# A change to a kernel

A Trainium2 kernel in Tile. Each change is traced through the code before it is run; then its result is given, and at the end why.

## The inputs

From the reference program:

~~~python
D_MODEL = 1024
BATCH = 1
SEQ = 256
DEPTH = 2
HEAD_DIM = 64
GDN_WIDTH = 3 * D_MODEL // 8
CONV_WIDTH = D_MODEL // 4
FOX_WIDTH = D_MODEL - GDN_WIDTH - CONV_WIDTH
MIX_WIDTH = GDN_WIDTH + CONV_WIDTH + FOX_WIDTH
GDN_HEADS = GDN_WIDTH // HEAD_DIM
FOX_HEADS = FOX_WIDTH // HEAD_DIM
GDN_SHORT_CONV = 4
GDN_CHUNK = 64
CONV_KERNEL = 31
FOX_BLOCK = 128
FFN_DENSE = ((8 * D_MODEL // 3 + 127) // 128) * 128
N_EXPERTS = 8
TOP_K = 2
FFN_EXPERT = 7 * D_MODEL // 2
MOE_BLOCK = 128
N_DENSE = (DEPTH + 1) // 2
N_MOE = DEPTH // 2
DEEPNORM_ALPHA = (2 * DEPTH) ** 0.25
DEEPNORM_BETA = (8 * DEPTH) ** -0.25
LN_EPS = 1e-5
NORM_EPS = 1e-6
IN_SIZES = (GDN_WIDTH, GDN_WIDTH, GDN_WIDTH, GDN_HEADS, GDN_HEADS, GDN_WIDTH,
            2 * CONV_WIDTH,
            FOX_WIDTH, FOX_WIDTH, FOX_WIDTH, FOX_HEADS)
IN_COLS = sum(IN_SIZES)
CHUNK = 64
WINDOW = 128
WIN_CHUNKS = WINDOW // CHUNK
BAND = (WIN_CHUNKS + 1) * CHUNK
ATTN_WIDTH = D_MODEL // 2
LRU_WIDTH = D_MODEL
def setup_inputs(seed=0):
    out = dict(first_inputs(seed))
    for name, value in second_inputs(seed + 1).items():
        if name != "x":
            out[name + "_2"] = value
    return out
def setup_inputs(seed=0):
    import zlib
    import numpy as np
    out = dict(_drawn_inputs(seed))
    spreads = {}
    factors = {'gdn_norm_w': 3.478,
     'cnv_dw_b': 3.565,
     'cnv_ln_g': 3.551,
     'cnv_ln_b': 7.442,
     'gate_bias_2': 3.543,
     'attn_sinks_2': 23.894,
     'lru_ba_2': 8.0,
     'lru_bx_2': 4.388,
     'mem_norm_2': 8.0,
     'conv_b_2': 2.873,
     'ffn2_norm_2': 4.315}
    for name, (base, spread) in spreads.items():
        noise = np.random.default_rng([zlib.crc32(name.encode()), seed]).standard_normal(out[name].shape)
        drawn = base * np.exp(spread * noise) if base else spread * noise
        out[name] = jnp.asarray(drawn.astype(out[name].dtype))
    for name, factor in factors.items():
        out[name] = (out[name] * factor).astype(out[name].dtype)
    return out
~~~

## The kernel

This version passes the check below. Parts that the changes do not touch are left out, as marked.

~~~python
import math
from contextlib import ExitStack
import numpy as np
import concourse.bass as bass
import concourse.tile as tile
from concourse import mybir
F32 = mybir.dt.float32
F32R = mybir.dt.float32r
BF16 = mybir.dt.bfloat16
I32 = mybir.dt.int32
AF = mybir.ActivationFunctionType
ALU = mybir.AluOpType
AX = mybir.AxisListType
PSUM = bass.MemoryType.PSUM
T = 256
D = 1024
KD = 8
FF = 2816
KF = 22
FE = 3584
NE = 8
ALPHA = 4.0 ** 0.25
CH = 2048
NEG = -1.0e30
LEVELS = (16, 32)
# ... lines 26 to 28 left out
    same = (j // 64) == (c // 64)
# ... lines 30 to 73 left out
C_OFF, C_ARR = _consts()
C_N = C_OFF["mL"][0]
C_F = (C_ARR.shape[1] - C_N) // 128
MASKS = ("mL", "mA", "mC") + tuple(f"M{b}" for b in LEVELS) + tuple(f"M_same{b}" for b in LEVELS + (64,))
def _cols(v):
    return np.ascontiguousarray(np.asarray(v).reshape(-1, 128).T)
def _params(inp):
    cols, rows = {}, {}
# ... lines 82 to 102 left out
def _pack(d, axis):
    offs, arrs, o = {}, [], 0
    for k, v in d.items():
        n = v.shape[-1]
        offs[k] = (o, n)
        arrs.append(v)
        o += n
    return offs, np.ascontiguousarray(np.concatenate(arrs, axis))
_SHAPES = {
# ... lines 112 to 123 left out
P_N, R_N = _pa.shape[1], _ra.shape[0]
SMALL = {
# ... lines 126 to 128 left out
STREAM = {
# ... lines 130 to 133 left out
RAW = 4
NG2 = 12
CS = 1024
FIRST = 768
NHL = 4
LATE = 1
MORE = 2
AHEAD = 3
FILL = (10, 21, 0, 0, 0)
NU = {'br': 32, 'm': 16, 'w': 18}
PSB = {'mm': 3, 'sm': 2, 'fx': 2, 'st': 1}
QPERM = [0, 4, 1, 5, 2, 6, 3, 7]
class K:
    def __init__(self, tc, nc, a, ctx):
        self.tc, self.nc, self.a, self.ctx = tc, nc, a, ctx
        self.log = {s: [] for s in STREAM}
        self.pos = {s: 0 for s in STREAM}
        self.cur = None
        ep = lambda **kw: ctx.enter_context(tc.tile_pool(**kw))
        self.base = ep(name="base", bufs=1)
        self.wp = ep(name="wp", bufs=1)
        self.pm = ep(name="pm", bufs=1, space=PSUM)
        self.ph = None
        self.more, self.nraw = 0, 0
        self.lazy, self.nlazy, self.pin = None, 0, False
    def act(self, out, in_, func, bias=0.0, scale=1.0, **kw):
        if func == AF.Copy:
            return self.nc.scalar.activation(out, in_, func, scale=scale, **kw)
        return self.nc.scalar.activation(out, in_, func, bias=bias, scale=scale, **kw)
    def tt(self, out, a, b, op):
        return self.nc.vector.tensor_tensor(out=out, in0=a, in1=b, op=op)
    def ts(self, out, a, s1, op0, s2=None, op1=None):
        if op1 is None:
            return self.nc.vector.tensor_scalar(out=out, in0=a, scalar1=s1, scalar2=None, op0=op0)
        return self.nc.vector.tensor_scalar(out=out, in0=a, scalar1=s1, scalar2=s2, op0=op0, op1=op1)
    def stt(self, out, a, s, b, op0, op1):
        return self.nc.vector.scalar_tensor_tensor(out=out, in0=a, scalar=s, in1=b, op0=op0, op1=op1)
    def mm(self, out, l, r, start, stop, **kw):
        return self.nc.tensor.matmul(out, lhsT=l, rhs=r, start=start, stop=stop, skip_group_check=True, **kw)
    def mm3(self, out, lp, rp, start, stop):
        (lh, ll), (rh, rl) = lp, rp
        self.mm(out, lh, rh, start, False)
        self.mm(out, lh, rl, False, False)
        self.mm(out, ll, rh, False, stop)
    def tr(self, out, in_):
        n = in_.shape[0]
        return self.nc.tensor.transpose(out, in_, self.c("ident")[:n, :n])
    def split(self, h, l, src, scale=None):
        if scale is None:
            self.act(h, src, AF.Copy)
            self.tt(l, src, h.bitcast(F32), ALU.subtract)
        else:
            self.act(h, src, AF.Copy, scale=scale)
            self.stt(l, src, scale, h.bitcast(F32), ALU.mult, ALU.subtract)
    def c(self, n):
        o, w = C_OFF[n]
        return self.cst[:, o:o + w]
    def p(self, n, i=None):
        o, w = P_OFF[n]
        return self.pc[:, o:o + w] if i is None else self.pc[:, o + i:o + i + 1]
    def r(self, n):
        o, w = R_OFF[n]
        return self.pr[:, o:o + w]
    def setup(self):
        nc, a = self.nc, self.a
        self.pc = self.base.tile([128, P_N], F32, name="pc")
        self.pr = self.base.tile([128, R_N], F32, name="pr")
        self.cst = self.base.tile([128, C_N], F32, name="cst")
        self.wrt = self.base.tile([128, KD, NE], F32, name="wrt")
        self.ready, self.done, self.once = 0, False, False
    def setup2(self):
# ... lines 205 to 217 left out
        t = self.base.tile([128, len(MASKS), 128], BF16, name="mkb")
        nc.gpsimd.tensor_copy(out=t, in_=f[:, :len(MASKS)])
        self.masks = {n: t[:, i] for i, n in enumerate(MASKS)}
        sel = self.base.tile([128, 512], F32R, name="selt")
# ... lines 222 to 224 left out
    def setup3(self):
# ... lines 226 to 232 left out
        self.identb = self.base.tile([128, 128], BF16, name="identb")
        keep(nc.vector.tensor_copy(out=self.identb, in_=self.c("ident")))
        w = lambda n, m: self.base.tile([128, m], F32, name=n)
# ... lines 236 to 255 left out
    def run_pieces(self, st, pieces, pre=None):
        i = 0
        while i < len(pieces):
# ... lines 259 to 264 left out
            while i < j:
# ... lines 266 to 269 left out
                hi = self.wp.tile([128, CS], F32R, name="hi", tag="hi", bufs=NHL)
                lo = self.wp.tile([128, CS], F32R, name="lo", tag="lo", bufs=NHL)
# ... lines 272 to 282 left out
    def raw(self):
        if self.more:
            self.nraw += 1
            if self.nraw % (RAW + self.more) == 0 or self.nraw % (RAW + self.more) > RAW:
                return self.ph.tile([128, CH], F32, name="raw2", tag="raw2", bufs=self.more)
        return self.wp.tile([128, CH], F32, name="raw", tag="raw", bufs=RAW)
    def load_chunk(self, st, pieces, n):
        off = self.pos[st]
        self.pos[st] += 128 * n
        self.log[st].append((tuple(pieces), off, n))
        raw = self.raw()
        src = self.a[st][off:off + 128 * n].rearrange("(p n) -> p n", p=128)
        self.nc.sync.dma_start(out=raw[:, :n], in_=src)
        return raw
    def bank(self, tag="mm", shape=(2, 256), dt=F32):
        return self.pm.tile([128] + list(shape), dt, name="ps_" + tag, tag=tag, bufs=PSB[tag])
    def sb(self, shape, name, dt=F32, bufs=1):
        return self.ph.tile([128] + list(shape), dt, name=name, tag=name, bufs=bufs)
    def projS(self, st, groups, K_, rhs, evict, korder=None, hook=None, pre=None):
        order = korder or list(range(K_))
        pieces = [(n, ix, k * 128, c0, 128) for g in groups for k in order for (n, ix, c0) in g]
        it = self.run_pieces(st, pieces, pre)
        i0 = 0
        self.pin = self.lazy is not None
        for g in groups:
            banks = [self.bank('mm' if j < PSB['mm'] else 'fx') for j in range((len(g) + 1) // 2)]
            for n, k in enumerate(order):
                rp = rhs(k)
                for j in range(len(g)):
                    _, lp = next(it)
                    self.mm3(banks[j // 2][:, j % 2], lp, rp, start=(n == 0 and (j % 2 == 0)), stop=(n == K_ - 1))
            self.pin, self.lazy = False, None
            if hook:
                hook()
            for j in range(0, len(g), 2):
                n = min(2, len(g) - j)
                evict(i0 + j, n, banks[j // 2][:, :n])
            i0 += len(g)
    def projM(self, st, name, idx, col0, w, K_, lhs, evict):
        pieces = [(name, idx, k * 128, col0, w) for k in range(K_)]
        it = self.run_pieces(st, pieces)
        banks = [self.bank(shape=(512,)) for _ in range(2)]
        for k in range(K_):
            lh, ll = lhs(k)
            _, rp = next(it)
            for t in range(2):
                s = slice(t * 128, t * 128 + 128)
                self.mm3(banks[t][:, :w], (lh[:, s], ll[:, s]), rp, start=(k == 0), stop=(k == K_ - 1))
        for t in range(2):
            evict(t, banks[t][:, :w])
    def stats(self, n, mean):
        st = self.bank("st", shape=(2, 2))
        keep = {}
        def mms(c, src, start, stop):
            for t in range(2):
                self.mm(st[:, t, c:c + 1], src[:, t * 128:t * 128 + 128], self.c("one"), start=start and t == 0, stop=stop)
        def add(c, z):
            late, last = c >= max(1, n - LATE), c == n - 1
            if mean:
# ... lines 342 to 347 left out
                else:
                    acc = keep.get('za')
                    if acc is None:
                        acc = keep['za'] = self.base.tile([128, T], F32, name="sz", tag="sz", bufs=1)
                    self.tt(acc, keep['z'], z, ALU.add)
                    keep['z'] = acc
            if c == 0:
                keep['q'] = self.base.tile([128, T], F32, name="sq", tag="sq", bufs=1)
# ... lines 356 to 366 left out
    def rstd(self, var, name):
        o = self.small([2], name + "_r")
        self.nc.gpsimd.tensor_tensor(out=o, in0=var, in1=self.c("mhalf"), op=ALU.pow)
        return o
    def small(self, shape, name, dt=F32, bufs=2):
        return self.base.tile([128] + list(shape), dt, name=name, tag=name, bufs=bufs)
# ... lines 373 to 388 left out
    def rms_finish(self, st, n=D):
        v = self.small([2], "rms_v")
        self.ts(v, st[:, :2, 1], 1.0 / n, ALU.mult, 1e-6, ALU.add)
        r = self.rstd(v, "rms")
        b = self.bank("sm", shape=(T,))
        for t in range(2):
            self.mm(b[:, t * 128:t * 128 + 128], r[:, t:t + 1].to_broadcast([128, 128]), self.c("ident"),
                    start=(t == 0), stop=True)
        R = self.small([T], "R", bufs=2)
        self.act(R, b, AF.Copy)
        return R, r
    def new_x(self, name):
        return self.base.tile([128, KD, T], F32, name=name, tag="xz", bufs=2)
    def new_hl(self):
        h = self.base.tile([128, KD, T], F32R, name="xh", tag="xh", bufs=1)
        l = self.base.tile([128, KD, T], F32R, name="xl", tag="xl", bufs=1)
        return h, l
    def tmp(self, name="tmp", shape=(T,), dt=F32):
        return self.base.tile([128] + list(shape), dt, name=name, tag="tmp", bufs=8)
    def xhl(self, k):
        while self.lazy and self.nlazy < min(KD, k + AHEAD):
            self.lazy(self.nlazy)
            self.nlazy += 1
        return self.xh[:, k], self.xl[:, k]
    def phase(self):
        return self.tc.tile_pool(name="phase", bufs=1)
    def ffn(self, st, n1, n3, n2, idx, evict, rms=None):
        box = {}
        h = self.ph.tile([128, KF, T], F32R, name="ffh", tag="ffh", bufs=1)
        l = self.ph.tile([128, KF, T], F32R, name="ffl", tag="ffl", bufs=1)
        def ev(i, n, ps):
            f = i // 2
            R = box.get('R')
            if R is not None:
                ab = self.sb([2, T], "ffab", bufs=3)
                self.tt(ab, ps, R[:, None, :].to_broadcast([128, 2, T]), ALU.mult)
            else:
                ab = ps
            s = self.tmp("ffs")
            self.act(s, ab[:, 0], AF.Silu)
            self.tt(s, s, ab[:, 1], ALU.mult)
            self.split(h[:, f], l[:, f], s)
        def rhs(k):
            pair = self.xhl(k)
            if rms and k == KD - 1 and not box:
                box['R'] = rms()
            return pair
# ... lines 436 to 441 left out
    def resid_ln(self):
        z = self.new_x("z")
        st, add = self.stats(KD, True)
        x = self.x
        def ev(c0, n, ps):
            for i in range(n):
                c = c0 + i
                self.stt(z[:, c], x[:, c], ALPHA, ps[:, i], ALU.mult, ALU.add)
                add(c, z[:, c])
        return z, st, ev
# ... lines 452 to 454 left out
        st, add = self.stats(KD, False) if gain else (None, None)
        def chunk(c):
            t1 = self.tmp()
            self.tt(t1, z[:, c], b[:, 0], ALU.mult)
            self.tt(t1, t1, b[:, 1], ALU.add)
            self.act(x[:, c], t1, AF.Identity, bias=self.p(bname, c), scale=self.p(gname, c))
            if hl:
                self.split(h[:, c], l[:, c], x[:, c], self.p(gain, c) if gain else None)
            if gain:
                add(c, x[:, c])
# ... lines 465 to 467 left out
    def ffn_block1(self, l):
        with self.phase() as self.ph:
            z, st, ev = self.resid_ln()
            self.ffn('s1', 'ffn_w1', 'ffn_w3', 'ffn_w2', l, ev)
            b = self.ln_finish(st, D, 1e-5)
            self.ln_apply(z, b, f"ln_ffn_g{l}", f"ln_ffn_b{l}")
    def resid_rms(self, scale, gain):
        z = self.new_x("z")
        st, add = self.stats(KD, False)
        x = self.x
        h, l = self.new_hl() if gain else (None, None)
        def ev(c0, n, ps):
            for i in range(n):
                c = c0 + i
                self.stt(z[:, c], ps[:, i], scale, x[:, c], ALU.mult, ALU.add)
                add(c, z[:, c])
                if gain:
                    self.split(h[:, c], l[:, c], z[:, c], self.p(gain, c))
        return z, st, h, l, ev
    def softmax_T(self, segs, sink=None, scale=1.0):
        ns = len(segs)
        m = self.small([2], "fmx", bufs=4)
        sm = self.small([2], "fsum", bufs=4)
        pp = self.ph.tile([128, 2, T], F32, name="fp", tag="fp", bufs=2)
        for j, (s, n) in enumerate(segs):
            self.nc.vector.tensor_reduce(out=m[:, j:j + 1], in_=s, axis=AX.X, op=ALU.max, negate=sink is None)
        if sink is not None:
            self.ts(m[:, :ns], m[:, :ns], sink, ALU.max, -1.0, ALU.mult)
        elif scale != 1.0:
            self.ts(m[:, :ns], m[:, :ns], scale, ALU.mult)
        for j, (s, n) in enumerate(segs):
            self.act(pp[:, j, :n], s, AF.Exp, bias=m[:, j:j + 1], scale=scale, accum_out=sm[:, j:j + 1])
        if sink is not None:
            es = self.small([2], "fes", bufs=4)
            self.act(es[:, :ns], m[:, :ns], AF.Exp, bias=sink)
            self.tt(sm[:, :ns], sm[:, :ns], es[:, :ns], ALU.add)
        self.nc.vector.reciprocal(sm[:, :ns], sm[:, :ns])
        pt = self.bank("fx", shape=(4, 128))
        i = 0
        for j, (s, n) in enumerate(segs):
            self.ts(pp[:, j, :n], pp[:, j, :n], sm[:, j:j + 1], ALU.mult)
            for kt in range(n // 128):
                self.tr(pt[:, i], pp[:, j, kt * 128:kt * 128 + 128])
                i += 1
        sT = self.ph.tile([128, 4, 128], F32, name="fpT", tag="fpT", bufs=3)
        self.act(sT[:, :i], pt[:, :i], AF.Copy)
        out, i = [], 0
        for s, n in segs:
            out.append(sT[:, i:i + n // 128])
            i += n // 128
        return out
    def mixer1(self, l, first=False):
        with self.phase() as self.ph:
            self._mixer1(l, first)
    def _mixer1(self, l, first):
        nc = self.nc
        x = self.x
        W = 'w_in'
        n0 = dict(q=0, k=384, v=768, gate=1164, ga=1548, gb=1804, fq=2060, fk=2444, fv=2828)
        cols = lambda n, m: [(W, l, n0[n] + i * 128) for i in range(m)]
# ... lines 528 to 532 left out
        G = self.sb([5, T], "G")
        def ev_qkv(i0, n, ps):
            for j in range(n):
                i = i0 + j
                if i < 2:
                    self.act(gl[:, i], ps[:, j], AF.Tanh, scale=0.5)
                    continue
                i -= 2
                acc = self.tmp("cacc")
                self.act(acc, ps[:, j], AF.Copy, scale=self.p(f"gcw{l}", i * 4 + 3))
                for s in (1, 2, 3):
                    self.stt(acc[:, s:], ps[:, j, :T - s], self.p(f"gcw{l}", i * 4 + 3 - s), acc[:, s:], ALU.mult, ALU.add)
                self.act(qkv[i // 3][:, i % 3], acc, AF.Silu)
        cl = cols('gb', 2) + cols('q', 9)
# ... lines 547 to 554 left out
        def ev_v(t, ps):
            self.act(fv[:, t], ps[:, :384], AF.Copy)
            self.tt(a1[:, t], ps[:, 384:402], self.r(f"sbias{l}"), ALU.add)
# ... lines 558 to 583 left out
        g, lnb, logf = val[:, :, 0:6], val[:, :, 6:12], val[:, :, 12:18]
        def ev_rest(i0, n, ps):
            for j in range(n):
                i = i0 + j
                if i < 2:
                    self.stt(uu[:, i], gl[:, i], 1.0, ps[:, j], ALU.add, ALU.mult)
                elif i < 5:
                    self.act(fq[:, i - 2], ps[:, j], AF.Copy, scale=0.125)
                elif i < 8:
                    self.act(fk[:, i - 5], ps[:, j], AF.Copy)
                else:
                    self.act(G[:, i - 8], ps[:, j], AF.Copy)
# ... lines 596 to 598 left out
        cl = cols('fq', 3) + cols('fk', 3) + cols('gate', 3)
# ... lines 600 to 618 left out
    def g1(self, name):
        return self.ph.tile([128, 3, 128], F32, name=name, tag="g1", bufs=6)
    def g2(self, name, shape=(3, T)):
        return self.ph.tile([128] + list(shape), F32, name=name, tag="g2", bufs=NG2)
    def rows_r(self, src, ps_rows):
        n = src.shape[2]
        rx = self.ph.tile([128, 2, 128], F32, name="rx", tag="rx", bufs=1)
        self.nc.gpsimd.memset(rx, 0.0)
        hi = rx[:, :, 0:n]
        hr = self.small([2, 12], "rxh", F32R, bufs=1)
        self.act(hr[:, :, :n], src, AF.Copy)
        self.nc.vector.tensor_copy(out=hi, in_=hr[:, :, :n].bitcast(F32))
        self.tt(rx[:, :, 32:32 + n], src, hi, ALU.subtract)
        for t in range(2):
            self.tr(ps_rows[:, t], rx[:, t])
    def gdn_squares(self, qkv):
        ss = self.bank("sm", shape=(2, 12))
        for i in range(6):
            sq = self.tmp("zq")
            self.act(sq, qkv[i // 3][:, i % 3], AF.Square)
            for t in range(2):
                self.mm(ss[:, t, 2 * i:2 * i + 2], sq[:, t * 128:t * 128 + 128], self.c("hsel"),
                        start=(i == 0 and t == 0), stop=True)
        return ss
    def gdn(self, l, qkv, lr, g, lnb, fill):
        nc = self.nc
        q, k, v = qkv
        H = lambda i, par: 2 * i + par
# ... lines 647 to 662 left out
        rows = self.ph.tile([128, T], F32R, name="rows", tag="rows", bufs=1)
        self.act(rows, rp.rearrange("p t c -> p (t c)"), AF.Copy)
        def decay(kind, mask, bias):
            out = [self.g2(f"dec{t}", (2, 3, 128)) for t in range(2)]
            for i in range(3):
# ... lines 668 to 678 left out
        def gram(dec, other):
            for t in range(2):
                s = slice(t * 128, t * 128 + 128)
                for par in range(2):
                    hp = slice(par * 64, par * 64 + 64)
                    pg = self.bank("sm", shape=(3, 128))
                    for i in range(3):
                        self.mm(pg[:, i], k[hp, i, s], other[hp, i, s], start=True, stop=True)
                    self.tt(dec[t][:, par], pg, dec[t][:, par], ALU.mult)
            return dec
        L = gram(decay(0, "mL", rL), k)
# ... lines 690 to 712 left out
        dl = self.ph.tile([128, 12, 16], F32, name="dl", tag="dl", bufs=1)
# ... lines 714 to 718 left out
        xt = self.ph.tile([128, 12, 16], F32, name="xt16", tag="xt16", bufs=1)
        nc.vector.tensor_copy(out=xt, in_=d16)
        prod = self.ph.tile([128, 12 * 16], F32, name="xpr", tag="xpr", bufs=1)
        for i0 in range(0, 16, 2):
            dd = self.ph.tile([128, 2, 192], F32, name="dd", tag="dd", bufs=2)
# ... lines 724 to 735 left out
        X = [self.g2("X", (6, 128)) for _ in range(2)]
        XT = [self.g2("XT", (6, 128)) for _ in range(2)]
        def expand(t, n, b):
            r = 128 // b
            self.tt(XT[t].rearrange("p m (r j) -> p m r j", r=r), n[:, :, None, :].to_broadcast([128, 6, r, b]),
                    self.masks[f"M_same{b}"].rearrange("p (r j) -> p r j", r=r)[:, None].to_broadcast([128, 6, r, b]),
                    ALU.mult)
        for b in LEVELS:
            for t in range(2):
                A = At[t]
# ... lines 746 to 754 left out
                for m in range(6):
                    self.mm(pz[:, m], A[:, m], xc[t][:, m], start=(m == 0), stop=True)
                z = self.tmp("zc", (6, b))
                self.act(z, pz, AF.Copy)
                pd = self.bank("sm", shape=(6, b))
# ... lines 760 to 762 left out
                n = self.ph.tile([128, 6, 2 * b], F32, name="xc", tag=f"xc{b}", bufs=2)
                self.act(n[:, :, 0:b], xc[t], AF.Copy, scale=self.c(f"up{b}"))
                self.stt(n[:, :, b:2 * b], xc[t], self.c(f"low{b}"), pd, ALU.mult, ALU.subtract)
                xc[t] = n
                expand(t, n, 2 * b)
# ... lines 768 to 770 left out
        for i in range(3):
            pe = self.bank("sm", shape=(T,))
            self.mm(pe, self.selq[:, i], rows, start=True, stop=True)
            ee = self.tmp("ee")
            self.act(ee, pe, AF.Exp)
            self.tt(qg[:, i], q[:, i], ee, ALU.mult)
# ... lines 777 to 802 left out
        S = [None]
        for c in range(1, 4):
            s = self.g1("S")
            nc.gpsimd.memset(s, 0.0)
            S.append(s)
        for c in range(4):
            t, half = divmod(c, 2)
# ... lines 810 to 817 left out
            if c < 3:
# ... lines 819 to 821 left out
                for a in range(2):
# ... lines 823 to 825 left out
                    else:
                        for i in range(3):
                            self.stt(S[c + 1][d, i, d], S[c][d, i, d], eg[d, i, c:c + 1], p2[d, i, d], ALU.mult, ALU.add)
            if half == 1:
                po = self.bank("sm", shape=(3, 128))
# ... lines 831 to 840 left out
    def gdn_out(self, l, oS, G, mh, ml):
        og = self.g2("og")
        for i in range(3):
            self.stt(og[:, i], oS[:, i], self.gnm[l][:, i:i + 1], G[:, i], ALU.mult, ALU.mult)
        for t in range(2):
            s = slice(t * 128, t * 128 + 128)
# ... lines 847 to 862 left out
    def conv_taps(self, l, uu):
        acc = self.cv = self.ph.tile([128, 2, T], F32, name="cvacc", tag="cv", bufs=1)
        w = lambda i, j: self.cdw[l][:, i * 31 + j:i * 31 + j + 1]
        for i in range(2):
            self.ts(acc[:, i], uu[:, i], w(i, 30), ALU.mult, self.p(f"cnv_dw_b{l}", i), ALU.add)
        yield
        for s in range(1, 31):
            for i in range(2):
                self.stt(acc[:, i, s:], uu[:, i, :T - s], w(i, 30 - s), acc[:, i, s:], ALU.mult, ALU.add)
            yield
    def conv_norm(self, l, G):
        acc = self.cv
        st, add = self.stats(2, True)
        for i in range(2):
            add(i, acc[:, i])
        b = self.ln_finish(st, 256, 1e-5)
        for i in range(2):
            t1 = self.tmp()
            self.tt(t1, acc[:, i], b[:, 0], ALU.mult)
            self.tt(t1, t1, b[:, 1], ALU.add)
            self.act(G[:, 3 + i], t1, AF.Identity, bias=self.p(f"cnv_ln_b{l}", i), scale=self.p(f"cnv_ln_g{l}", i))
    def fox(self, l, fq, fk, fv, logf, mh, ml):
        pc = self.bank("fx", shape=(2, 6))
        self.mm(pc[:, 0], self.c("triU"), logf[:, 0], start=True, stop=True)
        self.mm(pc[:, 1], self.c("one").to_broadcast([128, 128]), logf[:, 0], start=False, stop=False)
        self.mm(pc[:, 1], self.c("triU"), logf[:, 1], start=False, stop=True)
        cc = self.small([2, 6], "fcc", bufs=1)
        self.act(cc, pc, AF.Copy)
        pr = self.bank("fx", shape=(2, 128))
        self.rows_r(cc, pr)
        cr = self.ph.tile([128, T], F32R, name="cr", tag="cr", bufs=1)
        self.act(cr, pr.rearrange("p t c -> p (t c)"), AF.Copy)
        for i in range(3):
            PT = []
            for par in range(2):
# ... lines 898 to 901 left out
                for t, a, n in ((0, 0, 128), (1, 256, 256)):
# ... lines 903 to 908 left out
                    self.mm(ps[:, a:a + n], fq[hp, i, qt], fk[hp, i, :n], start=False, stop=True)
                    segs.append((ps[:, a:a + n], n))
                PT.append(self.softmax_T(segs))
            po = self.bank("fx", shape=(T,))
            for par in range(2):
                h = 2 * i + par
# ... lines 915 to 919 left out
    def moe(self, l):
        with self.phase() as self.ph:
            self.more, self.nraw = MORE, 0
            st = self._moe(l)
            self.more = 0
            return st
    def router_weights(self, l):
        sm = lambda sh, n: self.small(sh, n, bufs=1)
# ... lines 928 to 939 left out
        self.trib = self.base.tile([128, 2, 128], BF16, name="trib")
        self.nc.gpsimd.tensor_copy(out=self.trib[:, 0], in_=self.c("triS"))
        self.nc.gpsimd.memset(self.trib[:, 1], 1.0)
        ps = self.bank("sm", shape=(2, NE))
# ... lines 944 to 946 left out
    def resid_moe(self):
        z = self.new_x("z")
        x = self.x
        st = self.bank("st", shape=(2, 12))
        zt = [self.g2("zt", (4, 128)) for _ in range(2)]
        pt, keep = [None, None], {}
        def add(c):
# ... lines 954 to 961 left out
            if c == 0:
                keep['q'] = self.base.tile([128, T], F32, name="sq", tag="sq", bufs=1)
                self.act(keep['q'], z[:, c], AF.Square)
                return
            zq = self.tmp("zq")
            self.act(zq, z[:, c], AF.Square)
            if c < KD - LATE:
# ... lines 969 to 973 left out
        def ev(c0, n, ps):
            for c in range(c0, c0 + n):
                self.stt(z[:, c], x[:, c], ALPHA, ps[:, c - c0], ALU.mult, ALU.add)
                add(c)
        return z, (st, zt, pt), ev
    def route(self, z, st, zt, pt):
# ... lines 980 to 983 left out
        self.tt(v, m, m, ALU.mult)
        self.stt(v, st[:, :, 0], 1.0 / D, v, ALU.mult, ALU.subtract)
        self.ts(v, v, 0.0, ALU.max, 1e-5, ALU.add)
        r = self.rstd(v, "ln")
        mr = self.small([2], "ln_mr")
        self.stt(mr, m, -1.0, r, ALU.mult, ALU.mult)
        lg, wt = self.small([2, NE], "lg"), self.small([2, NE], "lgw")
        for t in range(2):
            self.stt(wt[:, t], self.rws[:, 0], mr[:, t:t + 1], self.rws[:, 1], ALU.mult, ALU.add)
            self.stt(lg[:, t], st[:, t, 2:2 + NE], r[:, t:t + 1], wt[:, t], ALU.mult, ALU.add)
        pair = lambda w, ax: (w[:, :, :, None] if ax else w[:, :, None, :]).to_broadcast([128, 2, NE, NE])
        gt, eq = self.small([2, NE, NE], "rgt", bufs=1), self.small([2, NE, NE], "req", bufs=1)
# ... lines 996 to 1003 left out
        self.ts(sel, place, 1.5, ALU.is_lt)
        rp = self.bank("fx", shape=(3, NE))
        for j, i, t in ((0, 0, 0), (1, 1, 0), (1, 0, 1), (2, 1, 0), (2, 1, 1)):
            self.mm(rp[:, j], self.trib[:, i], sel[:, t], start=(j == 0), stop=True)
# ... lines 1008 to 1013 left out
        for t in range(2):
            x0, hi = self.g2("x32", (4, 128)), part(xth, t, 0)
            self.act(hi, zt[t], AF.Identity, bias=mr[:, t:t + 1], scale=r[:, t:t + 1])
            self.act(x0, zt[t], AF.Identity, bias=mr[:, t:t + 1], scale=r[:, t:t + 1])
            self.tt(part(xtl, t, 0), x0, hi.bitcast(F32), ALU.subtract)
        for t in range(2):
            hi = part(xth, t, 1)
            self.act(hi, pt[t], AF.Identity, bias=mr[:, t:t + 1], scale=r[:, t:t + 1])
            self.tt(part(xtl, t, 1), x1[t], hi.bitcast(F32), ALU.subtract)
        rank = self.small([2, NE], "rank")
        self.stt(rank, rp[:, 0:2], 1.0, sel, ALU.add, ALU.mult)
        self.ts(rank, rank, -1.0, ALU.add)
        def rest():
# ... lines 1027 to 1042 left out
        def rest2():
            b = self.bank("st")
            for i, col in enumerate((r, mr)):
                for t in range(2):
                    self.mm(b[:, i, t * 128:t * 128 + 128], col[:, t:t + 1].to_broadcast([128, 128]), self.c("ident"),
                            start=(i == 0 and t == 0), stop=True)
            acc = self.new_x("acc")
            for c in range(KD):
                self.tt(acc[:, c], z[:, c], b[:, 0], ALU.mult)
                self.tt(acc[:, c], acc[:, c], b[:, 1], ALU.add)
            return acc
        def rest3(acc):
            for c in range(KD):
                self.act(acc[:, c], acc[:, c], AF.Identity, bias=self.ag[:, 1, c:c + 1], scale=self.ag[:, 0, c:c + 1])
        tok = lambda w: w.rearrange("p t c b a -> p t (c b) a")
        return tok(xth), tok(xtl), rank, rest, rest2, rest3
# ... lines 1059 to 1062 left out
        def gates():
            box['gate'], box['cnti'] = rest()
            return box['gate']
        def sums(n):
            if n == 0:
                box['acc'] = rest2()
            else:
                rest3(box['acc'])
            return box['acc']
# ... lines 1072 to 1082 left out
        st, add = self.stats(KD, True)
# ... lines 1084 to 1087 left out
    def _experts(self, l, xth, xtl, rank, gates, sums, tile_):
        nc = self.nc
        NB = FE // 512
# ... lines 1091 to 1095 left out
        def prep(e0):
            oh = self.ph.tile([128, 2, 2, 128], F32R, name="oh", tag="oh", bufs=2)
# ... lines 1098 to 1100 left out
            h = self.ph.tile([128, KD, 2, 128], F32R, name="xgh", tag="xgh", bufs=2)
            lo = self.ph.tile([128, KD, 2, 128], F32R, name="xgl", tag="xgl", bufs=2)
            for c in range(KD):
# ... lines 1104 to 1109 left out
                x32 = self.ph.tile([128, 2, 128], F32, name="xg32", tag="xg32", bufs=2)
                g, b = self.p(f"ln_mix_g{l}", c), self.p(f"ln_mix_b{l}", c)
                if e0 or c % 2:
                    self.act(x32, ps, AF.Identity, bias=b, scale=g)
                    self.act(h[:, c], x32, AF.Copy)
                else:
                    self.ts(x32, ps, g, ALU.mult, b, ALU.add)
                    self.act(h[:, c], ps, AF.Identity, bias=b, scale=g)
                self.tt(lo[:, c], x32, h[:, c].bitcast(F32), ALU.subtract)
            if e0 == 0:
                st['gate'] = gates()
            gate = st['gate']
            oht = self.ph.tile([128, 2, 2, 128], F32R, name="oht", tag="oht", bufs=2)
# ... lines 1123 to 1136 left out
        def up(e, fb):
# ... lines 1138 to 1145 left out
            s = self.ph.tile([128, 4, 128], F32, name="es", tag="es", bufs=2)
# ... lines 1147 to 1150 left out
        def down(e, fb, s):
# ... lines 1152 to 1154 left out
            hh = self.ph.tile([128, 4, 128], F32R, name="hh", tag="hh", bufs=2)
            hl = self.ph.tile([128, 4, 128], F32R, name="hl", tag="hl", bufs=2)
            self.split(hh, hl, pt)
            if fb == 0:
                st['y'] = [self.pm.tile([128, 512], F32, name=f"py{i}", tag="fx", bufs=PSB["fx"]) for i in range(2)]
# ... lines 1160 to 1166 left out
            if fb == NB - 1:
                oht, gs = xg[e][2:]
                yh = self.ph.tile([128, KD, 128], F32R, name="yh", tag="yh", bufs=1)
                yl = self.ph.tile([128, KD, 128], F32R, name="yl", tag="yl", bufs=1)
# ... lines 1171 to 1194 left out
    def u(self, tag, name, dt=F32, shape=(T,)):
        return self.ph.tile([128] + list(shape), dt, name=name, tag=tag, bufs=NU[tag])
    def ffn_block2(self, n, l, st, gain):
        with self.phase() as self.ph:
            z, st2, h, lo, ev = None, None, None, None, None
            box = {}
            def evict(c0, n_, ps):
                if not box:
                    box['r'] = self.resid_rms(0.5, gain)
                box['r'][4](c0, n_, ps)
            self.ffn('s2', f"{n}_w_gate_2", f"{n}_w_up_2", f"{n}_w_down_2", l, evict, lambda: self.rms_finish(st)[0])
            z, st2, h, lo, _ = box['r']
            self.x, self.xh, self.xl = z, h, lo
            return st2
    def mem_kv(self, l):
        mt = self.raw().rearrange("p (k t) -> p k t", k=KD)
        self.nc.sync.dma_start(out=mt, in_=self.a['mem'])
        st, add = self.stats(KD, False)
        for c in range(KD):
            add(c, mt[:, c])
        R, r = self.rms_finish(st)
# ... lines 1216 to 1219 left out
        W = 'w_mem_kv_2'
        km = [self.u("w", "km") for _ in range(4)]
        vm = [[self.u("w", "vm") for _ in range(2)] for _ in range(2)]
        def ev_k(i0, n, ps):
            for j in range(n):
                self.tt(km[i0 + j], ps[:, j], R, ALU.mult)
        def ev_v(t, ps):
            for i in range(2):
                self.act(vm[t][i], ps[:, i * T:i * T + T], AF.Copy, scale=r[:, t:t + 1])
        pr = lambda k: (mh[k], ml[k])
        self.projS('s2', [[(W, l, i * 128) for i in range(4)]], KD, pr, ev_k)
        self.projM('s2', W, l, 512, 512, KD, pr, ev_v)
        return km, vm
    def mixer2(self, l, st):
        with self.phase() as self.ph:
            return self._mixer2(l, st)
    def _mixer2(self, l, st):
        nc = self.nc
        W = 'w_in_2'
        R, r = self.rms_finish(st)
        Rb = lambda n: R[:, None, :].to_broadcast([128, n, T])
        o = dict(q=0, k=512, v=640, xr=768, yr=1792, cq=2816, g=3328)
        cols = lambda n, m: [(W, l, o[n] + i * 128) for i in range(m)]
        xr = self.new_x("xr")
        def lru_in(i0, n, ps):
            for j in range(n):
                i = i0 + j
                raw = self.tmp("xraw")
                self.tt(raw, ps[:, j], R, ALU.mult)
                self.act(xr[:, i], raw, AF.Identity, scale=self.p(f"cw2{l}", i * 4 + 3), bias=self.p(f"conv_b_2{l}", i))
                for s in (1, 2, 3):
                    self.stt(xr[:, i, s:], raw[:, :T - s], self.p(f"cw2{l}", i * 4 + 3 - s), xr[:, i, s:],
                             ALU.mult, ALU.add)
        cl = cols('xr', KD)
        self.projS('s2', [cl[:6], cl[6:]], KD, self.xhl, lru_in)
        lw = self.lru_load(l)
        A2 = self.raw().rearrange("p (k t) -> p k t", k=KD)
        aa = [self.u("w", "aa") for _ in range(KD)]
        gi = []
        for i in range(KD):
            ps = self.bank("sm")
            for j in range(2):
                self.mm(ps[:, j], lw[i][:, j], xr[:, i], start=(j == 0), stop=True)
            rr = self.tmp("rr")
            gi.append(self.u("m", "gi"))
            self.act(rr, ps[:, 0], AF.Tanh, scale=0.5, bias=self.hb["lru_ba"][l][:, i:i + 1])
            self.act(gi[i], ps[:, 1], AF.Tanh, scale=0.5, bias=self.hb["lru_bx"][l][:, i:i + 1])
            s8 = self.lsp[l][:, i:i + 1]
            self.act(aa[i], rr, AF.Exp, scale=s8, bias=s8)
            a2 = self.tmp("a2")
            self.act(a2, aa[i], AF.Square)
            self.ts(A2[:, i], a2, 1.0, ALU.min)
            self.stt(gi[i], gi[i], 1.0, xr[:, i], ALU.add, ALU.mult)
        self.act(A2, A2, AF.Sqrt, scale=-0.25, bias=self.c("quart"))
        nc.gpsimd.memset(A2[:, :, 0:1], 0.5)
        for i in range(KD):
            self.tt(gi[i], gi[i], A2[:, i], ALU.mult)
            nc.vector.tensor_tensor_scan(out=aa[i], data0=aa[i], data1=gi[i], initial=0.0, op0=ALU.mult, op1=ALU.add)
        hr = aa
        yr = self.new_x("yr")
        cl = cols('yr', KD)
        def ev_y(i0, n, ps):
            self.tt(yr[:, i0:i0 + n], ps, Rb(n), ALU.mult)
        self.projS('s2', [cl[i:i + 2] for i in range(0, KD, 2)], KD, self.xhl, ev_y)
        self.act(yr, yr, AF.Gelu_apprx_tanh)
        lh = [self.u("br", "lh", F32R) for _ in range(KD)]
        ll = [self.u("br", "ll", F32R) for _ in range(KD)]
        for i in range(KD):
            self.tt(hr[i], hr[i], yr[:, i], ALU.mult)
            self.split(lh[i], ll[i], hr[i])
        qs = [self.u("w", "qs") for _ in range(4)]
        kT = self.u("w", "k2")
        vt = self.u("w", "v2", shape=(2, 128))
        def ev_q(i0, n, ps):
            for j in range(n):
                i = i0 + j
                if i < 4:
                    self.stt(qs[i], ps[:, j], 0.125, R, ALU.mult, ALU.mult)
                else:
                    self.tt(kT, ps[:, j], R, ALU.mult)
        cl = cols('q', 5)
        self.projS('s2', [cl[0:2], cl[2:4], cl[4:5]], KD, self.xhl, ev_q)
        self.projM('s2', W, l, o['v'], 128, KD, self.xhl, lambda t, ps: self.act(vt[:, t], ps, AF.Copy, scale=r[:, t:t + 1]))
        oh = [self.u("br", "oh", F32R) for _ in range(4)]
        ol = [self.u("br", "ol", F32R) for _ in range(4)]
        dist = self.c("dist")
        for i in range(4):
            PT = []
            for kv in range(2):
                hp = slice(kv * 64, kv * 64 + 64)
                h = i + 4 * kv
                slope = 2.0 ** (-8.0 * (h + 1) / 8)
                ps = self.bank("fx", shape=(384,))
                ss = self.ph.tile([128, 384], F32, name="ss", tag="ss", bufs=2)
                for t, a, n in ((0, 0, 128), (1, 128, 256)):
                    self.mm(ps[:, a:a + n], qs[i][hp, t * 128:t * 128 + 128], kT[hp, :n], start=True, stop=True)
                self.stt(ss, dist, -slope, ps, ALU.mult, ALU.add)
                PT.append(self.softmax_T([(ss[:, :128], 128), (ss[:, 128:], 256)], sink=self.r(f"sinks{l}")[:, h:h + 1]))
            po = self.bank("fx", shape=(T,))
            for kv in range(2):
                for t in range(2):
                    for kt in range(t + 1):
                        self.mm(po[kv * 64:kv * 64 + 64, t * 128:t * 128 + 128], vt[:, kt, kv * 64:kv * 64 + 64],
                                PT[kv][t][:, kt], start=(kt == 0), stop=(kt == t))
            self.split(oh[i], ol[i], po)
        cl = cols('cq', 4)
        cq = [self.u("w", "cq") for _ in range(4)]
        def ev_c(i0, n, ps):
            for j in range(n):
                self.tt(cq[i0 + j], ps[:, j], R, ALU.mult)
        self.projS('s2', [cl[0:2], cl[2:4]], KD, self.xhl, ev_c)
        km, vm = self.mem_kv(l)
        mh = [self.u("br", "mah", F32R) for _ in range(4)]
        ml = [self.u("br", "mal", F32R) for _ in range(4)]
        for i in range(4):
            ps = self.bank("fx", shape=(2, T))
            for t in range(2):
                self.mm(ps[:, t], cq[i][:, t * 128:t * 128 + 128], km[i], start=True, stop=True)
            PT = self.softmax_T([(ps[:, t], T) for t in range(2)], scale=128.0 ** -0.5)
            po = self.bank("fx", shape=(T,))
            for t in range(2):
                for kt in range(2):
                    self.mm(po[:, t * 128:t * 128 + 128], vm[kt][i // 2][:, i % 2 * 128:i % 2 * 128 + 128], PT[t][:, kt],
                            start=(kt == 0), stop=(kt == 1))
            self.split(mh[i], ml[i], po)
        gates = {}
        def ev_g(c):
            def ev(i, n, ps):
                gg = self.u("w", "gg")
                self.tt(gg, ps[:, 0], R, ALU.mult)
                self.act(gg, gg, AF.Tanh, scale=0.5, bias=self.hb["gate_bias"][l][:, i * KD + c:i * KD + c + 1])
                gates[c, i] = gg
            return ev
# ... lines 1353 to 1355 left out
        def merge(c):
            br = (('w_attn_out_2', 4, oh, ol), ('w_mem_out_2', 4, mh, ml), ('w_lru_out_2', 8, lh, ll))
            first = None
            for b, (n, K_, h_, l_) in zip((0, 2, 1), br):
                g = gates[c, b]
                def ev(i, n_, ps):
                    self.stt(g, g, 1.0, ps[:, 0], ALU.add, ALU.mult)
                self.projS('s2', [[(n, l, c * 128)]], K_, lambda k: (h_[k], l_[k]), ev)
                if first is None:
                    first = g
# ... lines 1366 to 1368 left out
        NG = 5
        for c in range(NG):
            self.projS('s2', gcol(c), KD, self.xhl, ev_g(c))
        for c in range(KD):
            merge(c)
            if c + NG < KD:
                self.projS('s2', gcol(c + NG), KD, self.xhl, ev_g(c + NG))
        z, st2, h, lo, ev = self.resid_rms(1.0, f"ffn2_norm_2{l}")
        groups = [[('w_out_2', l, c * 128) for c in range(0, 4)]] + [[('w_out_2', l, c * 128)] for c in range(4, 8)]
        self.projS('s2', groups, KD, lambda k: (gh[k], gl[k]), ev)
        self.x, self.xh, self.xl = z, h, lo
        return st2
    def load_x(self, ap):
        x = self.x = self.new_x("x")
        self.nc.sync.dma_start(out=x[:, :2], in_=ap[:, :2])
    def load_rest(self):
        self.nc.sync.dma_start(out=self.x[:, 2:], in_=self.a['x'][:, 2:])
    def split_x(self, gain=None):
        self.xh, self.xl = self.new_hl()
        for c in range(KD):
            self.split(self.xh[:, c], self.xl[:, c], self.x[:, c], self.p(gain, c) if gain else None)
    def x_stats(self):
        st, add = self.stats(KD, False)
        for c in range(KD):
            add(c, self.x[:, c])
        return st
    def final(self, st, out):
        R, _ = self.rms_finish(st)
        y = self.new_x("y")
        for c in range(KD):
            self.stt(y[:, c], self.x[:, c], self.p("final_norm", c), R, ALU.mult, ALU.mult)
            self.nc.sync.dma_start(out=out[:, c], in_=y[:, c])
    def lru_load(self, l):
        nc = self.nc
        w = [self.u("m", "lruw", shape=(2, 128)) for _ in range(KD)]
        for t in w:
            nc.gpsimd.memset(t, 0.0)
        for j in range(2):
            for i0 in (0, 4):
                c = self.u("m", "lruc", shape=(4, 64))
                nc.sync.dma_start(out=c, in_=self.a['lru'][l, j, :, i0:i0 + 4])
                for i in range(4):
                    for a in range(2):
                        s = slice(a * 64, a * 64 + 64)
                        nc.gpsimd.tensor_copy(out=w[i0 + i][s, j, s], in_=c[s, i])
        return w
    def run(self, out):
        self.load_x(self.a['x'])
        self.setup()
        self.mixer1(0, True)
        self.ffn_block1(0)
        self.mixer1(1)
        st = self.moe(1)
        for l in range(2):
            st = self.ffn_block2('ffn1', l, st, f"mix_norm_2{l}")
            st = self.mixer2(l, st)
            st = self.ffn_block2('ffn2', l, st, "ffn1_norm_21" if l == 0 else None)
        self.final(st, out)
# ... lines 1427 to 1442 left out
def _stream(inp, log, size):
    out = np.empty((size,), np.float32)
    cache = {}
    for pieces, off, n in log:
        dst = out[off:off + 128 * n].reshape(128, n)
        o = 0
        for name, idx, row, col, w in pieces:
            if (name, idx) not in cache:
                cache[name, idx] = _weight(inp, name, idx)
            dst[:, o:o + w] = cache[name, idx][row:row + 128, col:col + w]
            o += w
    return out
def _smalls(inp):
    g = lambda n: np.asarray(inp[n])
    tl = lambda m: np.ascontiguousarray(m.T.reshape(KD, 128, T).transpose(1, 0, 2))
    cols, rows = _params(inp)
    lru = np.stack([g('lru_wa_2'), g('lru_wx_2')], 1)
    return {
        'x': tl(g('x')[0]), 'mem': tl(g('mem_2')[0]), 'cst': C_ARR, 'pc': _pack(cols, 1)[1],
        'pr': _pack(rows, 0)[1][None, :],
        'wrt': np.ascontiguousarray(g('moe_router')[0].reshape(KD, 128, NE).transpose(1, 0, 2)),
        'lru': np.ascontiguousarray(lru.reshape(2, 2, 8, 2, 64, 64).transpose(0, 1, 3, 4, 2, 5)).reshape(2, 2, 128, 8, 64),
    }
def _build(nc, tc_cls, main):
    a = {}
    for n, s in SMALL.items():
        a[n] = nc.dram_tensor("in_" + n, list(s), F32, kind="ExternalInput").ap()
    for n, s in STREAM.items():
        a[n] = nc.dram_tensor("in_" + n, [s], F32, kind="ExternalInput").ap()
    out = nc.dram_tensor("out_0", [128, KD, T], F32, kind="ExternalOutput").ap()
    with tc_cls(nc) as tc:
        with ExitStack() as ctx:
            k = K(tc, nc, a, ctx)
            main(k, out)
    return k
def kernel(**inputs):
    import concourse.bacc as _bacc
    import concourse.tile as _tile
    from concourse.bass_utils import run_bass_kernel_spmd as _run
    nc = _bacc.Bacc("TRN2", target_bir_lowering=False, num_devices=1)
    k = _build(nc, _tile.TileContext, lambda k, out: k.run(out))
    arrays = {"in_" + n: v for n, v in _smalls(inputs).items()}
    for n, s in STREAM.items():
        arrays["in_" + n] = _stream(inputs, k.log[n], s)
    r = _run(nc, [arrays], core_ids=[0])
    y = r.results[0]["out_0"]
    return np.ascontiguousarray(y.transpose(2, 1, 0).reshape(T, D))[None]
~~~

## The check

Each version is built for the chip and then run in the instruction-level simulator with its race detector on. The run must end, and the outputs must be finite and agree with the reference within bounds. A version can fail by a data race, a semaphore race, a deadlock, NaN or inf, wrong values, a read of memory that it has not written, or a refusal by the build. The simulator fills memory that was never written with NaN and refuses most reads of bytes that still belong to an earlier tile. Tile gives a tile its slot at its first write; tiles of one tag take their slots in the order in which the code first writes them, while other ready work may be reordered; a deadlock over slots is found when the kernel is built. The race detector takes semaphore waits and drains, with what follows from them, as order. Queue order serves between TensorE's matmuls and transposes, except in the row-tile case below; on another engine it does not order a compute instruction's write after an earlier compute instruction's read, whatever the distance. It also counts as data races, when nothing orders them, two engines on one PSUM bank and 32-partition quadrant, reads included; two matmuls from different row tiles of one tiling mode into one bank and quadrant; and two Pool instructions in which different Q7 cores both read or both write the same 16 partitions, the cores being counted from each operand's start partition. A wait on an engine's compute instruction covers its earlier compute instructions. Most reads of SBUF or PSUM bytes last written under another tensor's name are refused, padding included.

## Change 1, to the kernel above

~~~diff
--- before.py
+++ after.py
@@ -1241,27 +1241,24 @@
         o = dict(q=0, k=512, v=640, xr=768, yr=1792, cq=2816, g=3328)
         cols = lambda n, m: [(W, l, o[n] + i * 128) for i in range(m)]
         xr = self.new_x("xr")
+        gi = [self.u("m", "gi") for _ in range(KD)]
         def lru_in(i0, n, ps):
             for j in range(n):
-                i = i0 + j
-                raw = self.tmp("xraw")
-                self.tt(raw, ps[:, j], R, ALU.mult)
-                self.act(xr[:, i], raw, AF.Identity, scale=self.p(f"cw2{l}", i * 4 + 3), bias=self.p(f"conv_b_2{l}", i))
-                for s in (1, 2, 3):
-                    self.stt(xr[:, i, s:], raw[:, :T - s], self.p(f"cw2{l}", i * 4 + 3 - s), xr[:, i, s:],
-                             ALU.mult, ALU.add)
+                self.tt(gi[i0 + j], ps[:, j], R, ALU.mult)
         cl = cols('xr', KD)
         self.projS('s2', [cl[:6], cl[6:]], KD, self.xhl, lru_in)
         lw = self.lru_load(l)
         A2 = self.raw().rearrange("p (k t) -> p k t", k=KD)
         aa = [self.u("w", "aa") for _ in range(KD)]
-        gi = []
-        for i in range(KD):
+        def lru(i):
+            raw = gi[i]
+            self.act(xr[:, i], raw, AF.Identity, scale=self.p(f"cw2{l}", i * 4 + 3), bias=self.p(f"conv_b_2{l}", i))
+            for s in (1, 2, 3):
+                self.stt(xr[:, i, s:], raw[:, :T - s], self.p(f"cw2{l}", i * 4 + 3 - s), xr[:, i, s:], ALU.mult, ALU.add)
             ps = self.bank("sm")
             for j in range(2):
                 self.mm(ps[:, j], lw[i][:, j], xr[:, i], start=(j == 0), stop=True)
             rr = self.tmp("rr")
-            gi.append(self.u("m", "gi"))
             self.act(rr, ps[:, 0], AF.Tanh, scale=0.5, bias=self.hb["lru_ba"][l][:, i:i + 1])
             self.act(gi[i], ps[:, 1], AF.Tanh, scale=0.5, bias=self.hb["lru_bx"][l][:, i:i + 1])
             s8 = self.lsp[l][:, i:i + 1]
@@ -1270,17 +1267,19 @@
             self.act(a2, aa[i], AF.Square)
             self.ts(A2[:, i], a2, 1.0, ALU.min)
             self.stt(gi[i], gi[i], 1.0, xr[:, i], ALU.add, ALU.mult)
+        yr = self.new_x("yr")
+        cl = cols('yr', KD)
+        def ev_y(i0, n, ps):
+            self.tt(yr[:, i0:i0 + n], ps, Rb(n), ALU.mult)
+        step = iter(range(KD))
+        self.projS('s2', [cl[i:i + 2] for i in range(0, KD, 2)], KD, self.xhl, ev_y,
+                   hook=lambda: [lru(next(step)) for _ in range(2)])
         self.act(A2, A2, AF.Sqrt, scale=-0.25, bias=self.c("quart"))
         nc.gpsimd.memset(A2[:, :, 0:1], 0.5)
         for i in range(KD):
             self.tt(gi[i], gi[i], A2[:, i], ALU.mult)
             nc.vector.tensor_tensor_scan(out=aa[i], data0=aa[i], data1=gi[i], initial=0.0, op0=ALU.mult, op1=ALU.add)
         hr = aa
-        yr = self.new_x("yr")
-        cl = cols('yr', KD)
-        def ev_y(i0, n, ps):
-            self.tt(yr[:, i0:i0 + n], ps, Rb(n), ALU.mult)
-        self.projS('s2', [cl[i:i + 2] for i in range(0, KD, 2)], KD, self.xhl, ev_y)
         self.act(yr, yr, AF.Gelu_apprx_tanh)
         lh = [self.u("br", "lh", F32R) for _ in range(KD)]
         ll = [self.u("br", "ll", F32R) for _ in range(KD)]
@@ -1309,7 +1308,7 @@
                 hp = slice(kv * 64, kv * 64 + 64)
                 h = i + 4 * kv
                 slope = 2.0 ** (-8.0 * (h + 1) / 8)
-                ps = self.bank("fx", shape=(384,))
+                ps = self.bank("sm", shape=(384,))
                 ss = self.ph.tile([128, 384], F32, name="ss", tag="ss", bufs=2)
                 for t, a, n in ((0, 0, 128), (1, 128, 256)):
                     self.mm(ps[:, a:a + n], qs[i][hp, t * 128:t * 128 + 128], kT[hp, :n], start=True, stop=True)
@@ -1332,7 +1331,7 @@
         mh = [self.u("br", "mah", F32R) for _ in range(4)]
         ml = [self.u("br", "mal", F32R) for _ in range(4)]
         for i in range(4):
-            ps = self.bank("fx", shape=(2, T))
+            ps = self.bank("sm", shape=(2, T))
             for t in range(2):
                 self.mm(ps[:, t], cq[i][:, t * 128:t * 128 + 128], km[i], start=True, stop=True)
             PT = self.softmax_T([(ps[:, t], T) for t in range(2)], scale=128.0 ** -0.5)
~~~

### Trace

1. The diff, hunk by hunk.
- Hunk 1a: the eight `gi` tiles of tag "m" are created before the `xr` projection. `lru_in` now writes only `gi[i0 + j] = ps * R`; the `xraw` tiles of tag "tmp" go.
- Hunk 1b: the convolution into `xr[:, i]` and the gate loop become `lru(i)`, which reads `gi[i]` as `raw` and later overwrites it. `gi.append(...)` goes.
- Hunk 2: `yr` (tag "xz") and its projection move ahead of the `Sqrt` on `A2`; `lru` is called twice per group through `hook`.
- Hunks 3 and 4: the attention score banks move from PSUM tag "fx" to "sm", shapes `(384,)` and `(2, T)`.

2. Slots of tag "m". `NU = {'br': 32, 'm': 16, 'w': 18}` gives 16 slots. The users in this stretch are `gi` (8 tiles), and in `lru_load` the line `w = [self.u("m", "lruw", shape=(2, 128)) for _ in range(KD)]` (8 tiles) and `c = self.u("m", "lruc", shape=(4, 64))` (2 × 2 = 4 tiles). Each is 256 fp32, 1 KiB per partition, so the slot size does not change. The phase pool is opened afresh in `mixer2`, so all 16 slots start free. `mem_kv` and `merge`, partly left out, come later in the code and do not bear on this count.

3. The count on the passing code, as a test of the method. Order of first writes: `lruw` 0 to 7 (memsets), `lruc` 0 to 3 (DMAs), then `gi` 0 to 7. After the `lruc` DMAs, 12 slots are taken. Each `lruc` is released after its eight `tensor_copy` reads, which need only the `lruw` tiles. `gi[0..3]` take the four free slots, and `gi[4..7]` take slots freed by `lruc` or by used `lruw`. Even with all `gi` and all `lruw` held, the total is 16, which agrees with the constant.

4. The order of first writes after the change. Tiles of one tag are first written in code order, and a slot is given at the first write.
- `self.projS('s2', [cl[:6], cl[6:]], KD, self.xhl, lru_in)`: the first group evicts with (i0, n) = (0, 2), (2, 2), (4, 2), writing `gi[0..5]`; the second with (6, 2), writing `gi[6..7]`. Slots taken: 8.
- `lw = self.lru_load(l)`: `nc.gpsimd.memset(t, 0.0)` on `w[0]` to `w[7]`. Slots taken: 16.
- First trip, j = 0, i0 = 0: `nc.sync.dma_start(out=c, ...)` is the first write of `lruc` 0, the seventeenth tile of the tag. It needs one of the 16 to be released.

5. Can any of the 16 be released before that DMA? A tile is released only after all its accessors.
- `w[i]`: its last accessors are the matmuls `self.mm(ps[:, j], lw[i][:, j], xr[:, i], ...)` in `lru(i)`. They read what `nc.gpsimd.tensor_copy(out=w[i0 + i][s, j, s], in_=c[s, i])` writes. For `w[0..3]` these copies read `lruc` 0 (j = 0) and `lruc` 2 (j = 1). For `w[4..7]` they read `lruc` 1 and 3, whose first writes come after that of `lruc` 0. No `w` tile is released before `lruc` 0 is loaded.
- `gi[i]`: the convolution in `lru(i)` reads it early, but the same tile is then written by `self.act(gi[i], ps[:, 1], AF.Tanh, ...)`. That needs `ps[:, 1]` from the matmul on `lw[i][:, 1]`, which needs `lruc` 2 or 3. Its last reader is later still, `tensor_tensor_scan(out=aa[i], data0=aa[i], data1=gi[i], ...)`, after the `Sqrt` over all of `A2`.

The cycle is closed: the DMA into `lruc` 0 needs a slot, every slot is held by a `gi` or `lruw` tile, and each of those has an accessor that depends on that DMA. Reordering of other ready work does not open it, since the eight `gi` writes and eight memsets must precede `lruc` 0 by the tag order. The need is at least 17 slots against 16, already at l = 0.

6. Slots of tag "xz", `bufs=2`. Does moving `yr` form a second cycle? On entry `self.x` (the `z` of `ffn_block2`) holds a slot, and `resid_rms` later reads it through `x = self.x` in `self.stt(z[:, c], ps[:, i], scale, x[:, c], ...)`. So one slot serves `xr`, then `yr`, then the next `z`. First write of `xr` is now in `lru(0)`, in the hook of group 0. In `projS` the hook runs before `evict`, so `xr` is written first and `ev_y` of group 0 then writes `yr[:, 0:2]`, which needs `xr` released. `xr` is last read in `lru(7)`, in the hook of group 3. The `lru` calls do not read `yr`, and their banks are of tag "sm", so by data they can run ahead of `ev_y`. The `yr` groups take one "mm" bank each, three slots: groups 0 to 2 can hold their banks while group 3 waits for `ev_y` of group 0. Nothing here makes `lru(6)` and `lru(7)` wait for group 3's matmuls; since other ready work may be reordered, they can run while those matmuls wait for a bank, so "xz" alone likely forms no cycle. It is met later than the one in step 5.

7. Values in `lru(i)`. `raw = gi[i]` holds `ps * R` as `xraw` did. The `Identity` activation and three `stt` taps read it, and the `Tanh` write to `gi[i]` depends on the matmul that reads the finished `xr[:, i]`, so it follows those reads. `step = iter(range(KD))` serves 4 groups × 2 calls = 8 values, 0 to 7, without running out. `aa[i]` and `A2[:, i]` are all written before the `Sqrt` in code order. The arithmetic is unchanged.

8. `A2` comes from `self.raw()`, tag "raw" with `RAW = 4`. It is now held while the `yr` weights stream through `load_chunk`, leaving three slots for the stream. Those are released as the chunks are consumed; `run_pieces` is partly left out, so no more is claimed.

9. Hunks 3 and 4. `(384,)` fp32 is 1536 bytes and `(2, T)` fp32 is 2048 bytes, each within one 2 KiB bank. `lru` already uses `self.bank("sm")` at (2, 256), so "sm" does not grow, and 3 + 2 + 2 + 1 = 8 banks remain. Each `ps` is a tile of its own, released after the `stt` into `ss` or after the `Exp` reads in `softmax_T`; neither needs another "sm" bank. The kv = 0 and kv = 1 row tiles write separate tiles. The operands stay VectorE and ScalarE reads of PSUM, one PSUM tensor input each. These hunks close cleanly.

10. Weighing. The slot cycle on tag "m" in step 5 follows from printed lines and holds on every schedule, and it is met at the first `lruc` DMA of layer 0. The "xz" wait of step 6 is likely no cycle of its own. The values and the PSUM retagging show no fault. The forecast is a deadlock over slots, reported when the kernel is built.

Verdict before the run: it deadlocks (chance of passing: 3 in 100).

### Result

The version deadlocked.

~~~text
DeadlockException: Deadlock detected!
Tile lruc_26657 (needed by I-26658, InstDMACopy from kernel.py::1408) is waiting for a slot of tag 'm' of pool 'phase' (bufs=16); all of that tag's slots are held by gi_26389, gi_26390, gi_26391, gi_26392, gi_26393, gi_26394, gi_26395, gi_26396, lruw_26641, lruw_26642, lruw_26643, lruw_26644, lruw_26645, lruw_26646, lruw_26647, lruw_26648.
Tile yr_26706 (needed by I-26796, InstTensorTensor from kernel.py::164) is waiting for a slot of tag 'xz' of pool 'base' (bufs=2); all of that tag's slots are held by xr_26388, z_25839.
If the tiles on a line above must be live at the same time, raise bufs= for their tag or give some of them another tag.
  line 1482, in kernel: k = _build(nc, _tile.TileContext, lambda k, out: k.run(out))
  line 1472, in _build: with tc_cls(nc) as tc:
~~~

## Trying a fix

Step 5 found the "m" fault: `lruc_26657` waits behind eight `gi` and eight `lruw` tiles. Step 6 named the possible "xz" wait: `yr_26706` behind `xr_26388` and `z_25839`. Moving `gi` to "w" takes 16 of 18 slots there; a `tmp` tile per `lru(i)` frees the "xz" slot of `xr`.

~~~diff
--- before.py
+++ after.py
@@ -1241,6 +1241,5 @@
         o = dict(q=0, k=512, v=640, xr=768, yr=1792, cq=2816, g=3328)
         cols = lambda n, m: [(W, l, o[n] + i * 128) for i in range(m)]
-        xr = self.new_x("xr")
-        gi = [self.u("m", "gi") for _ in range(KD)]
+        gi = [self.u("w", "gi") for _ in range(KD)]
         def lru_in(i0, n, ps):
             for j in range(n):
@@ -1253,10 +1252,11 @@
         def lru(i):
             raw = gi[i]
-            self.act(xr[:, i], raw, AF.Identity, scale=self.p(f"cw2{l}", i * 4 + 3), bias=self.p(f"conv_b_2{l}", i))
+            xc = self.tmp("xconv")
+            self.act(xc, raw, AF.Identity, scale=self.p(f"cw2{l}", i * 4 + 3), bias=self.p(f"conv_b_2{l}", i))
             for s in (1, 2, 3):
-                self.stt(xr[:, i, s:], raw[:, :T - s], self.p(f"cw2{l}", i * 4 + 3 - s), xr[:, i, s:], ALU.mult, ALU.add)
+                self.stt(xc[:, s:], raw[:, :T - s], self.p(f"cw2{l}", i * 4 + 3 - s), xc[:, s:], ALU.mult, ALU.add)
             ps = self.bank("sm")
             for j in range(2):
-                self.mm(ps[:, j], lw[i][:, j], xr[:, i], start=(j == 0), stop=True)
+                self.mm(ps[:, j], lw[i][:, j], xc, start=(j == 0), stop=True)
             rr = self.tmp("rr")
             self.act(rr, ps[:, 0], AF.Tanh, scale=0.5, bias=self.hb["lru_ba"][l][:, i:i + 1])
@@ -1267,5 +1267,5 @@
             self.act(a2, aa[i], AF.Square)
             self.ts(A2[:, i], a2, 1.0, ALU.min)
-            self.stt(gi[i], gi[i], 1.0, xr[:, i], ALU.add, ALU.mult)
+            self.stt(gi[i], gi[i], 1.0, xc, ALU.add, ALU.mult)
         yr = self.new_x("yr")
         cl = cols('yr', KD)
~~~

Tag "m" now holds 8 `lruw` and 4 `lruc`, 12 of 16. Tag "w" holds 8 `gi` and 8 `aa`, and `qs` follows as the scans release `gi`. Each `lru(i)` needs three of the 8 `tmp` slots, and `yr` needs only the slot beside `z`. No space is added. The remaining risk is `A2` held in "raw" while the `yr` weights stream, with part of `run_pieces` unseen; a pass is likely. Chance of passing: 87 in 100.

The patched version passed the check.

The pass confirms that the two edits together clear the build; neither was run alone, so the need for the `xc` edit is not proven, and no chip ran the patched version. It cures the fault and keeps the overlap and the score banks on "sm". What it gives up is slack: `gi` takes eight slots of "w", and `xc` adds a third "tmp" tile to each `lru(i)`. By the count, calling `self.lru_load(l)` before the `xr` projection would also mend tag "m"; that was not run.

## Why change 1 failed

The rule comes from the check as stated: a tile gets its slot at its first write, and tiles of one tag are first written in code order, so a staging tile behind its own consumers can wait for a slot that they never free. Before the change `gi` was first written after the four `lruc` loads, at 8 + 4 = 12 slots, and `lruc` never waited.

For "xz" the rule is the same, but the last read of `xr`, in `lru(7)`, lay behind the first cycle. That wait follows from it; whether it would deadlock alone is not run.

On a chip. The build stops while the instructions are being ordered, so no program exists and nothing reaches a chip.

The trace in hindsight. Steps 4 and 5 decided it, and both hold. The message also shows the "xz" wait raised in step 6, but does not settle whether it would deadlock without the "m" cycle. The patched version does not settle it either, since its convolution output is a "tmp" tile and `xr` no longer takes an "xz" slot. Step 6 left the "xz" wait at likely, and step 8 left `run_pieces` open; neither carried the verdict. The pass agrees with steps 7 and 9 on the values and the score banks.

To carry over. When a change moves a tile's first write earlier or lengthens its life, list that tag's first writes in code order against `bufs`. For each tile over the count, staging tiles included, check that some current holder can be released without that tile or anything that waits for it.
